# A change to a kernel

A Trainium2 kernel in raw Bass. Each change is traced through the code before it is run; then its result is given, and at the end why.

## The inputs

From the reference program:

~~~python
D_MODEL = 1024
BATCH = 1
SEQ = 512
DEPTH = 1
HEAD_DIM = 64
N_HEADS = 8
N_KV_HEADS = 2
GROUP = N_HEADS // N_KV_HEADS
WINDOW = 128
BLOCK = 128
ATTN_SCALE = HEAD_DIM ** -0.5
ATTN_WIDTH = N_HEADS * HEAD_DIM
KV_WIDTH = N_KV_HEADS * HEAD_DIM
CONV_GROUPS = 8
CONV_WIDTH = CONV_GROUPS * 64
CONV_K = 3
IN_WIDTH = ATTN_WIDTH + 2 * KV_WIDTH + 3 * CONV_WIDTH + 2 * D_MODEL
D_FF = 2816
FFN_CONV_K = 3
NORM_EPS = 1e-5
HEAD_DIM_2 = D_MODEL // 16
NSA_HEADS = 6
NSA_KV_GROUPS = 2
NSA_HPG = NSA_HEADS // NSA_KV_GROUPS
CMP_BLOCK = 32
CMP_STRIDE = 16
CMP_HIDDEN = 2 * HEAD_DIM_2
SLC_BLOCK = 64
SLC_TOPN = 16
WINDOW_2 = 512
NSA_QBLOCK = 64
FORCE_BONUS = 1000.0
NEG_BIG = -1e30
LB_FLOOR = 1e-30
SB_HEADS = 4
SB_QBLOCK = 128
HG_HEADS = 6
HG_KDIM = HEAD_DIM_2
HG_VDIM = HEAD_DIM_2
HG_CHUNK = 64
NUM_BUCKETS = 32
MAX_DISTANCE = 128
D_NSA = NSA_HEADS * HEAD_DIM_2
D_KV = NSA_KV_GROUPS * HEAD_DIM_2
D_SB = SB_HEADS * HEAD_DIM_2
D_HG = HG_HEADS * HG_VDIM
LN_EPS = 1e-5
def setup_inputs(seed=0):
    out = dict(first_inputs(seed))
    for name, value in second_inputs(seed + 1).items():
        if name != "x":
            out[name + "_2"] = value
    return out
def setup_inputs(seed=0):
    import zlib
    import numpy as np
    out = dict(_drawn_inputs(seed))
    spreads = {}
    factors = {'sinks': 8.0,
     'ffn_norm': 3.853,
     'cmp_pos_2': 8.0,
     'w_ck1_2': 5.496,
     'w_ck2_2': 5.618,
     'hg_norm_w_2': 5.923,
     'ln_b_2': 2.667,
     'rel_bias_2': 5.353}
    for name, (base, spread) in spreads.items():
        noise = np.random.default_rng([zlib.crc32(name.encode()), seed]).standard_normal(out[name].shape)
        drawn = base * np.exp(spread * noise) if base else spread * noise
        out[name] = jnp.asarray(drawn.astype(out[name].dtype))
    for name, factor in factors.items():
        out[name] = (out[name] * factor).astype(out[name].dtype)
    return out
~~~

## The kernel

This version passes the check below. Parts that the changes do not touch are left out, as marked.

~~~python
from contextlib import ExitStack
import numpy as np
import concourse.bass as bass
from concourse import mybir
F = mybir.dt.float32
FR = mybir.dt.float32r
U32 = mybir.dt.uint32
ALU = mybir.AluOpType
ACT = mybir.ActivationFunctionType
AX = mybir.AxisListType
P = 128
S = 512
# ... lines 13 to 16 left out
W1 = 0
# ... lines 18 to 27 left out
B2_C, B2_K, B2_Q, B2_V, B2_SQ, B2_SK, B2_Z, N_B2 = 10, 12, 14, 17, 21, 23, 25, 33
# ... lines 29 to 41 left out
C_NTRI = 512
C_LEV = 640
C_ROW = 640 + 1792
C_ONE = C_ROW + 1
C_N = C_ONE + 128
LEVELS = [64, 32, 16, 8, 4, 2, 1]
# ... lines 48 to 57 stand in the diff
                continue
            if isinstance(t, dict):
                t = list(t.values())
            if isinstance(t, list):
# ... lines 62 to 81 stand in the diff
            f(e)
class Bank:
    def __init__(self, ap):
        self.ap, self.free = ap, []
class Banks:
    def __init__(self, banks):
        self.idle = list(banks)
    def get(self):
        return self.idle.pop(0) if self.idle else None
    def give(self, bank, toks):
# ... lines 92 to 138 stand in the diff
    with ctx:
        def sem(name):
# ... lines 141 to 147 stand in the diff
        s_x = [sem(f"s_x{i}") for i in range(4)]
        s_misc = [sem(f"s_m{i}") for i in range(10)]
# ... lines 150 to 156 stand in the diff
        XH = sb("XH", [P, 8, S], FR)
        XL = sb("XL", [P, 8, S], FR)
        H = sb("H", [P, 4, D])
        PPt = sb("PPt", [P, PP_N])
        C = sb("C", [P, C_N])
        RW = sb("RW", [P, R_N])
        st = sb("st", [P, 64])
        ID = C[:, C_ID:C_ID + 128]
# ... lines 165 to 167 left out
        for t in range(4):
            t_x.append(act.dma(H[:, t, :], x[t * P:(t + 1) * P, :], s_x[t], 16))
        act.dma(C[:, :], cst, s_par, 16)
        act.dma(PPt[:, :], pp, s_par, 32)
        t_par = act.dma(RW[:, :], rows.partition_broadcast(P), s_par, 48)
# ... lines 173 to 178 left out
        t_w, t_hi, t_lo, t_used = {}, {}, {}, {}
        def load(i):
            if i < N_SLOTS:
                w = widths[i]
                t_w[i] = sp.dma(raw[i % NR][:, 0:w], wp[i, :, 0:w], s_w[i % NR], 16 * (i // NR + 1),
                                t_hi.get(i - NR), t_lo.get(i - NR))
        def split(i):
# ... lines 186 to 194 stand in the diff
        def slot(i):
            for j in range(i, i + NH):
                if j - NH < 0 or (j - NH) in t_used:
                    split(j)
# ... lines 199 to 206 stand in the diff
            b = yield from take(banks)
            wh, wl = slot(i)
            pe.wait(b.free, None if isinstance(x_tok, dict) else x_tok)
            for k in range(nk):
                if isinstance(x_tok, dict):
                    pe.wait(x_tok[k])
# ... lines 213 to 221 stand in the diff
            banks.give(b, evac(b.ap, tok))
            yield
        def tm(i0, width, nk, evac, Xh=None, Xl=None, x_tok=None, per=2):
            Xh, Xl = Xh or XH, Xl or XL
            bs = []
            for t in range(4):
                bs.append((yield from take(banks)))
            for s0 in range(0, nk, per):
# ... lines 230 to 232 left out
                for t in range(4):
# ... lines 234 to 236 left out
                    for k in ks:
                        if x_tok is not None:
                            pe.wait(x_tok[k])
                        ws = slice((k - s0) * width, (k - s0 + 1) * width)
                        ts = slice(t * P, (t + 1) * P)
# ... lines 242 to 250 stand in the diff
                    if ks[-1] == nk - 1:
                        banks.give(b, evac(t, b.ap, tok))
                    yield
        def drain(g):
            for _ in g:
                pass
        def chain(*gs):
            for g in gs:
                yield from g
        def par(col, n=1):
            return PPt[:, col:col + n]
        def split_out(src, hi, lo, *waits, scale=None, bias=None):
            if scale is not None:
                a = act.do(lambda e: e.activation(hi, src, ACT.Identity, scale=scale), *waits)
                d = dve.do(lambda e: e.scalar_tensor_tensor(lo, src, scale, hi.bitcast(F), ALU.mult, ALU.subtract), a, *waits)
            elif bias is not None:
                a = act.do(lambda e: e.activation(hi, src, ACT.Identity, bias=bias), *waits)
                d = dve.do(lambda e: e.scalar_tensor_tensor(lo, src, bias, hi.bitcast(F), ALU.add, ALU.subtract), a, *waits)
            else:
                a = act.do(lambda e: e.copy(hi, src), *waits)
                d = dve.do(lambda e: e.tensor_tensor(lo, src, hi.bitcast(F), ALU.subtract), a, *waits)
            return [a, d]
        def rms_cols(t_h, base, eps, junk):
            sq = []
            for t in range(4):
                sq.append(act.do(lambda e, t=t: e.activation(junk, H[:, t, :], ACT.Square,
                                                             accum_out=st[:, base + t:base + t + 1]),
                                 t_h[t], sq[-1] if sq else None))
            cs = slice(base, base + 4)
# ... lines 280 to 282 left out
        def to_XT(src, t_src, x_free, gcol=None):
            toks = {}
            for k in range(8):
# ... lines 286 to 293 left out
                toks[k] = split_out(b.ap[:, :], XH[:, k, :], XL[:, k, :], tok, x_free,
                                    scale=None if gcol is None else par(gcol + k))
# ... lines 296 to 339 left out
        def ev_v(t, ps, tok):
            t_v.append(dve.do(lambda e: e.tensor_tensor(V[:, t, :], ps[:, 0:128], RW[:, R_VB:R_VB + 128], ALU.add),
# ... lines 342 to 344 left out
        drain(chain(
            *[fm(i, ev_q(i), x_tok=xt if i == 0 else None) for i in range(4)],
            fm(SLOT_K, ev_k),
# ... lines 348 to 351 left out
        a1 = {"n": 0, "sc": [None] * 3, "pt": [None] * 3, "l": {}, "o": None, "seq": []}
        def attn1(qb, i):
            u = a1["n"] % 3
            a1["n"] += 1
# ... lines 356 to 359 left out
            for j in range(2):
                b = yield from take(banks)
# ... lines 362 to 368 left out
                tt = dve.do(lambda e, j=j, h=h, b=b: e.tensor_tensor_reduce(
                    SC[:, u, j, 0:kn], b.ap[:, 0:kn], band, -0.125, nsink[:, h:h + 1],
                    ALU.add, ALU.min, nm(qb, h)), t_s, t_ns, a1["sc"][u])
                banks.give(b, [tt])
# ... lines 373 to 379 stand in the diff
                for c in range(nb):
                    t_t = pe.do(lambda e, j=j, c=c, b=b: e.transpose(
                        b.ap[:, (j * nb + c) * 128:(j * nb + c + 1) * 128], SC[:, u, j, c * 128:(c + 1) * 128], ID))
# ... lines 383 to 389 stand in the diff
            pe.wait(t_c, t_v[max(qb - 1, 0):qb + 1], bo.free)
            for j in range(2):
                h = i + 4 * j
                for c in range(nb):
                    kb = k0 // 128 + c
                    t_p = pe.do(lambda e, j=j, c=c, h=h, kb=kb: e.matmul(
                        bo.ap[:, h * 64:h * 64 + 64], PT[:, u, (j * nb + c) * 128:(j * nb + c + 1) * 128],
                        V[:, kb, j * 64:j * 64 + 64], start=(c == 0), stop=(c == nb - 1)))
            a1["pt"][u] = t_p
            a1["seq"].append((qb, i))
            assert a1["seq"] == sorted(a1["seq"])
            if i < 3:
                return
            t_l = [a1["l"][qb, h] for h in range(8)]
# ... lines 404 to 414 left out
            b = yield from take(banks)
# ... lines 416 to 426 left out
        def conv_tile(c):
            s = {}
            def ev_cc(ps, tok):
                s["cc"] = act.do(lambda e: e.activation(CA[:, :], ps[:, :], ACT.Identity, bias=par(PP_B + 10 + c)),
                                 tok, cv["a"], t_old)
                return [s["cc"]]
            def ev_cx(ps, tok):
                s["p"] = dve.do(lambda e: e.scalar_tensor_tensor(CB[:, :], ps[:, :], par(PP_B + 14 + c), CA[:, :],
                                                                 ALU.add, ALU.mult), tok, s["cc"], cv["b"])
                cv["a"] = s["p"]
                wc = PP_CW + 3 * c
                y2 = act.do(lambda e: e.activation(CC[:, :], CB[:, :], ACT.Identity, scale=par(wc + 2)), s["p"], cv["c"])
                y1 = dve.do(lambda e: e.scalar_tensor_tensor(CC[:, 1:S], CB[:, 0:S - 1], par(wc + 1), CC[:, 1:S],
                                                             ALU.mult, ALU.add), y2)
                s["y"] = dve.do(lambda e: e.scalar_tensor_tensor(CC[:, 2:S], CB[:, 0:S - 2], par(wc), CC[:, 2:S],
                                                                 ALU.mult, ALU.add), y1)
                return [s["p"]]
            def ev_cb(ps, tok):
                z = dve.do(lambda e: e.scalar_tensor_tensor(CB[:, :], ps[:, :], par(PP_B + 6 + c), CC[:, :],
                                                            ALU.add, ALU.mult), tok, s["y"])
                cv["c"] = z
                t_cv.append(split_out(CB[:, :], CVH[:, c, :], CVL[:, c, :], z, t_old))
                cv["b"] = t_cv[-1]
                return [z]
# ... lines 451 to 457 stand in the diff
            u = n % 2
            s = {}
            def ev_g(j):
                def f(ps, tok):
                    s[j] = act.do(lambda e: e.activation(GA[:, u, j, :], ps[:, :], ACT.Sigmoid,
                                                         bias=par(PP_B + 18 + 8 * j + n)), tok, gaf[u], t_old)
                    return [s[j]]
                return f
            def ev_br(j):
                def f(ps, tok):
                    s[2 + j] = dve.do(lambda e: e.tensor_tensor(GA[:, u, j, :], ps[:, :], GA[:, u, j, :], ALU.mult),
                                      tok, s[j])
                    return [s[2 + j]]
                return f
            i = SLOT_GATE + 3 * n
            yield from fm(i, ev_g(0))
            yield from fm(i + 1, ev_g(1))
            yield from until(lambda: len(t_ath) == 4)
            yield from fm(i + 2, ev_br(0), ATH, ATL, t_ath, 4, 0, last=False)
            yield from fm(i + 2, ev_br(1), CVH, CVL, t_cv, 4, 4)
# ... lines 478 to 484 stand in the diff
                cs = slice(c * 512, c * 512 + 512)
                r = dve.do(lambda e: e.tensor_tensor(H[:, t, cs], ps[:, :], H[:, t, cs], ALU.add), tok, t_x[t],
                           t_xs)
                t_h[t] = [*t_h.get(t, []), r]
# ... lines 489 to 492 left out
        t_pe_wout = t_used[SLOT_WOUT + 7]
        p1.close()
        if dbg == 1:
            sp.dma(out.rearrange("(t p) d -> p t d", p=P), H[:, :, :], s_out, 16, [t_h[t] for t in range(4)])
            sp.wait((s_out, 16))
        if dbg is None or dbg > 1:
            pv = ExitStack()
            OH = sb("OH", [32, S], F, pv)
            RB = sb("RB", [32, 6], F, pv)
            RBB = sb("RBB", [32, 6, P], F, pv)
# ... lines 503 to 506 left out
            sp.dma(OH[:, :], oneh, s_misc[2], 16, t_old)
            t_rb = sp.dma(RB[:, :], relb, s_misc[2], 32)
            t_rbb = dve.do(lambda e: e.tensor_copy(RBB[:, :, :], RB[:, :].rearrange("b (h o) -> b h o", o=1).to_broadcast([32, 6, P])), t_rb)
            v = [dve.do(lambda e: e.memset(VE[:, :, 512:1024], NEG))]
            for h in range(6):
                bk = banks.get()
                tk = pe.do(lambda e, h=h, bk=bk: e.matmul(bk.ap[:, :], RBB[:, h, :], OH[:, :], start=True, stop=True), t_rbb, bk.free)
                v.append(act.do(lambda e, h=h, bk=bk: e.copy(VE[:, h, 0:512], bk.ap[:, :]), tk))
                banks.give(bk, [v[-1]])
            t_v = sp.dma(vec_dram, VE[:, :, :], s_misc[6], 16, v)
# ... lines 517 to 561 left out
            for hf in range(2):
                t_g = {}
                drain(chain(*[up_tile(hf, j) for j in range(11)]))
# ... lines 565 to 580 left out
        if dbg == 2:
            sp.dma(out.rearrange("(t p) d -> p t d", p=P), H[:, :, :], s_out, 16, [t_h[t] for t in range(4)])
            sp.wait((s_out, 16))
        if dbg is None or dbg > 2:
# ... lines 585 to 587 left out
            A = sb("A", [P, 28248], F, p3)
# ... lines 589 to 606 left out
            W1 = region(12216, 2048)
            W2 = region(14264, P)
            PO = region(14392, 32)
            HC = region(14424, 4, 31)
# ... lines 611 to 615 left out
            SQ = region(15064, 2, S)
            SK = region(16088, 2, S)
# ... lines 618 to 636 left out
            O = H
# ... lines 638 to 647 left out
            OML = sm2[:, 3:6]
# ... lines 649 to 665 left out
            base = SLOT_B2
            t_hb, t_hk, t_hq, t_hv, t_g, t_sq, t_sk, t_av = {}, {}, {}, [], [], {}, {}, []
# ... lines 668 to 670 left out
            def ev_f(i):
                def f(ps, tok):
                    u = i % 2
                    hk, hb = HG[:, i, 1, :], HG[:, i, 2, :]
                    a = act.do(lambda e: e.activation(T1[:, u, :], ps[:, :], ACT.Sigmoid), tok, t1f[u])
                    b = act.do(lambda e: e.activation(hk, ps[:, :], ACT.Sigmoid, scale=-1.0), tok)
                    t_hk[i] = dve.do(lambda e: e.tensor_scalar(hk, hk, OML[:, i:i + 1], None, ALU.mult), b, t_lb)
                    c = act.do(lambda e: e.activation(T1[:, u, :], T1[:, u, :], ACT.Ln, bias=LBF[:, i:i + 1],
                                                      scale=OML[:, i:i + 1]), a, t_lb)
                    r = []
                    for q in range(4):
                        cs = slice(q * 128, q * 128 + 128)
                        r.append(dve.do(lambda e, cs=cs: e.tensor_tensor_scan(
                            hb[:, cs], ones, T1[:, u, cs], 0.0, ALU.mult, ALU.add), c, t_one))
# ... lines 685 to 696 stand in the diff
                g = act.do(lambda e: e.activation(HI[:, t, 384:402], ps[:, 384:402], ACT.Sigmoid), tok)
                r = act.do(lambda e: e.copy(HI[:, t, 0:384], ps[:, 0:384]), tok)
                t_hv.append(r)
                t_g.append(g)
                return [r, g]
            def ev_a(t, ps, tok):
                t_av.append(act.do(lambda e: e.copy(AV[:, t, :], ps[:, :]), tok))
# ... lines 704 to 706 left out
            hg = {"ta": None, "t": [None, None], "q1": None, "qu": [None, None], "dex": None}
            c4 = lambda ap: ap.rearrange("p (c t) -> p c t", c=4)
            def hgrn(p):
# ... lines 710 to 714 left out
                x1 = act.do(lambda e: e.activation(T1[:, 1, :], b, ACT.Exp), t_hb[p], hg["t"][1])
                x0 = act.do(lambda e: e.activation(T1[:, 0, :], T1[:, 0, :], ACT.Exp), d)
                s0 = dve.do(lambda e: e.tensor_tensor(DEX[:, 2:3], b[:, 255:256], b[:, 383:384], ALU.add), t_hb[p], hg["dex"])
# ... lines 718 to 723 stand in the diff
                    pe.wait(bk.free, t_hk[p], t_hq[p])
                    for c in range(4):
                        cs = slice(c * 128, c * 128 + 128)
                        tk = pe.do(lambda e, r=r, cs=cs, bk=bk: e.matmul(bk.ap[:, cs], kk_[r, cs], q[r, cs],
                                                                         start=True, stop=True))
                    t_ta[j] = dve.do(lambda e, j=j, bk=bk: e.tensor_tensor(
# ... lines 730 to 736 stand in the diff
                k2 = []
                for m, (blk, col) in enumerate(((0, 4), (1, 5), (0, 6))):
                    k2.append(dve.do(lambda e, m=m, blk=blk, col=col: e.tensor_scalar(
                        K2[:, m, :], K1[:, blk * 128:blk * 128 + 128], DEX[:, col:col + 1], None, ALU.mult), k1, s2, hg["q1"]))
                hg["dex"] = k2
                t_off = []
                def off(half):
                    for j in range(2):
                        r = slice(64 * j, 64 * j + 64)
                        bk = yield from take(banks)
                        pe.wait(bk.free, q1, k1, k2)
                        for m in range(3):
                            ci, cj = PAIRS[3 * half + m]
                            ks = K1[r, ci * 128:ci * 128 + 128] if half == 0 else K2[r, m, :]
                            hg["q1"] = pe.do(lambda e, m=m, ks=ks, r=r, cj=cj, bk=bk: e.matmul(
                                bk.ap[:, m * 128:m * 128 + 128], ks, Q1[r, cj * 128:cj * 128 + 128], start=True, stop=True))
                        a = act.do(lambda e, j=j, bk=bk: e.copy(
                            TA[:, j, 512 + 384 * half:896 + 384 * half], bk.ap[:, 0:384]), hg["q1"], taf, t_hb)
                        banks.give(bk, [a])
                        t_off.append(a)
# ... lines 757 to 774 left out
                def prod(n, m):
                    l, u = LEVELS[n], n % 2
                    for j in range(2):
                        r = slice(64 * j, 64 * j + 64)
                        bk = yield from take(banks)
                        pe.wait(bk.free, m)
                        for c in range(4):
                            tk = pe.do(lambda e, r=r, c=c, bk=bk: e.matmul(
# ... lines 783 to 786 left out
                        dat = bk.ap[:, 0:256].rearrange("p (n l) -> p n l", l=l)
                        t_ta[j] = dve.do(lambda e, o_=o_, msk=msk, dat=dat: e.copy_predicated(o_, msk, dat), tk, t_ta[j])
                        banks.give(bk, [t_ta[j]])
# ... lines 790 to 808 stand in the diff
                    h = 2 * p + j
                    for cj in range(4):
                        src = [(cj, cj * 128)] + [(ci, 512 + 128 * m) for m, (ci, c2_) in enumerate(PAIRS) if c2_ == cj]
                        for z, (ci, col) in enumerate(src):
                            tk = pe.do(lambda e, j=j, h=h, cj=cj, ci=ci, col=col, z=z, n_=len(src): e.matmul(
                                bk.ap[:, (cj * 2 + j) * 64:(cj * 2 + j) * 64 + 64], TA[:, j, col:col + 128],
                                HI[:, ci, h * 64:h * 64 + 64], start=(z == 0), stop=(z == n_ - 1)))
                hg["ta"] = tk
                ov = O[:, :, 640 + 128 * p:768 + 128 * p]
                a = act.do(lambda e: e.copy(ov, bk.ap[:, :].rearrange("p (t c) -> p t c", t=4)), tk, t_x2, t_turned)
                s = act.do(lambda e: e.activation(T1[:, 0, :], bk.ap[:, :], ACT.Square), tk, hg["t"][0])
# ... lines 820 to 826 left out
            def hgrn_norm():
                r = dve.do(lambda e: e.tensor_scalar(RS, RS, 1.0 / 64, 1e-6, ALU.mult, ALU.add), list(t_ohg.values()))
                r = act.do(lambda e: e.activation(RS, RS, ACT.Sqrt), r)
                act.quiet(lambda e: e.preload_act_table_set(LNEXP))
# ... lines 831 to 843 left out
            def stick(h):
# ... lines 845 to 847 left out
                t_spk, t_a, t_cs, zbs = {}, {}, [], {}
                kc = lambda T, kb, c0: T[:, OFF[kb] + c0 - 128 * kb:OFF[kb] + S - 128 * kb]
                def first(kb):
# ... lines 851 to 856 left out
                    tz = pe.do(lambda e: e.matmul(zb.ap[:, cs], SK[r, h // 2, c0:c0 + 128], SQ[r, h // 2, cs],
                                                  start=True, stop=False, skip_group_check=True),
                               zb.free, t_sq[h // 2], t_sk[h // 2])
                    ee = EE[:, w, cs]
                    a = act.do(lambda e: e.activation(ee, zb.ap[:, cs], ACT.Abs), tz, sf["ee"][w], t_hgdone)
                    b = act.do(lambda e: e.activation(ee, ee, ACT.Exp, scale=-1.0), a)
                    c = act.do(lambda e: e.activation(ee, ee, ACT.Ln, bias=1.0), b)
                    sp_ = kc(SPb, kb, c0)
                    d = dve.do(lambda e: e.scalar_tensor_tensor(sp_, zb.ap[:, cs], 0.0, ee, ALU.max, ALU.add),
                               c, sf["sp"], t_hgdone)
                    sf["ee"][w] = d
                    dg = SPb[:, OFF[kb]:OFF[kb] + 128]
                    t_spk[kb] = [d, dve.do(lambda e: e.tensor_tensor(dg, dg, STR, ALU.mult), d)]
                def second(kb):
                    c0 = kb * 128
                    cs = slice(c0, S)
                    zb = zbs[kb]
                    pe.wait(t_spk[kb])
                    sp_, aa = kc(SPb, kb, c0), kc(AA, kb, c0)
                    t_c = pe.do(lambda e: e.matmul(zb.ap[:, cs], C[:, C_NTRI:C_NTRI + 128], sp_,
                                                   start=False, stop=(kb == 3), skip_group_check=True))
                    for k2 in range(kb + 1, 4):
                        c2 = slice(k2 * 128, S)
                        t_c = pe.do(lambda e, k2=k2, c2=c2: e.matmul(zb.ap[:, c2], C[:, C_ONE:C_ONE + 128],
                                                                     kc(SPb, k2, k2 * 128), start=False, stop=(k2 == 3),
                                                                     skip_group_check=True))
                    t_cs.append(t_c)
                    a = act.do(lambda e: e.activation(aa, zb.ap[:, cs], ACT.Exp), t_c, sf["aa"])
                    banks.give(zb, [a])
                    dg = AA[:, OFF[kb]:OFF[kb] + 128]
                    t_a[kb] = [a, dve.do(lambda e: e.tensor_tensor(dg, dg, STR, ALU.mult), a)]
# ... lines 888 to 898 stand in the diff
                ob = sf["o"]
                pe.wait(t_av)
                for qb in range(4):
                    for kb in range(qb + 1):
                        pe.wait(t_a[kb])
                        at = OFF[kb] + 128 * (qb - kb)
                        tk = pe.do(lambda e, qb=qb, kb=kb, at=at: e.matmul(
                            ob.ap[:, (qb * 2 + u) * 64:(qb * 2 + u) * 64 + 64], AA[:, at:at + 128],
                            AV[:, kb, 256 + h * 64:320 + h * 64], start=(kb == 0), stop=(kb == qb)))
                sf["aa"] = tk
                if u == 1:
                    c = 384 + 64 * (h - 1)
                    t_osb.append(act.do(lambda e: e.copy(O[:, :, c:c + 128], ob.ap[:, :].rearrange("p (t c) -> p t c", t=4)),
# ... lines 912 to 918 stand in the diff
                for s in range(2):
                    yield from until(lambda: s in t_src)
# ... lines 921 to 927 left out
                    for g in range(2):
                        bks.append((yield from take(banks)))
                    for half in range(2):
                        for g in range(2):
                            rr = slice(64 * g, 64 * g + 64)
                            pe.wait(bks[g].free, r, w1t)
                            for l in range(16 * half, 16 * half + 16):
                                tk = pe.do(lambda e, rr=rr, l=l, bb=bks[g]: e.matmul(
                                    bb.ap[:, 0:31], W1[rr, (l % 16) * 128:(l % 16) * 128 + 128], BLK[rr, l, :],
                                    start=(l == 0), stop=(l == 31)))
                                if l % 8 == 7:
# ... lines 939 to 952 stand in the diff
                    tk = pe.do(lambda e, g=g: e.matmul(bk.ap[64 * g:64 * g + 64, 0:31], W2[:, 0:64], HC[:, g, :],
                                                       start=True, stop=True))
                a = act.do(lambda e: e.copy(KCT, bk.ap[:, 0:31]), tk)
                banks.give(bk, [a])
                b2 = yield from take(banks)
                pe.wait(b2.free)
                for g in range(2):
                    tk = pe.do(lambda e, g=g: e.matmul(b2.ap[0:31, 64 * g:64 * g + 64], HC[:, 2 + g, :], W2[:, 64:128],
                                                       start=True, stop=True))
                b = act.do(lambda e: e.copy(VC, b2.ap[0:31, 0:128].rearrange("p (g d) -> p g d", g=2)), tk)
                banks.give(b2, [b])
                for qb in range(4):
                    u0 = 415 - 128 * qb
                    n0 = min(31, (512 - u0 + 15) // 16)
                    if n0:
                        mc, ms_ = MC[:, :, qb, 0:n0], M[:, :, u0:u0 + 16 * n0 - 15:16]
                        t_mc.append(dve.do(lambda e, mc=mc, ms_=ms_: e.tensor_copy(mc, ms_), t_M))
                    if n0 < 31:
                        u1 = u0 + 16 * n0 - 512
                        mc, ms_ = MC[:, :, qb, n0:31], ME[:, :, u1:u1 + 16 * (31 - n0) - 15:16]
                        t_mc.append(dve.do(lambda e, mc=mc, ms_=ms_: e.tensor_copy(mc, ms_), t_M))
                t_cmp.extend([a, b])
                yield
# ... lines 976 to 982 stand in the diff
                g, i = h // 3, h % 3
                r = slice(64 * g, 64 * g + 64)
                if br == 0:
                    w, kT, tks = 31, KCT[r, :], t_cmp
                    bias = MC[:, h, qb, :]
                else:
                    w, kT, tks = 128 * qb + 128, NK[r, br - 1, 0:128 * qb + 128], t_nk[br - 1]
                    bias = M[:, h, 384 - 128 * qb:512]
                n = idx(br, qb, h)
                sbk = yield from take(banks)
# ... lines 993 to 995 left out
                tt = dve.do(lambda e: e.tensor_tensor_reduce(sc, sbk.ap[:, 0:w], bias, -0.125, BIG,
                                                             ALU.add, ALU.min, NMn[:, n:n + 1]),
                            ts, t_M, t_mc, fr["sc"][u], t_cmp)
                banks.give(sbk, [tt])
# ... lines 1000 to 1006 stand in the diff
                if br == 0:
                    tp = pe.do(lambda e: e.transpose(tbk.ap[0:31, 0:128], SC2[:, u, 0:31], ID))
                    cp = dve.do(lambda e: e.tensor_copy(PT2[0:31, u, 0:128], tbk.ap[0:31, 0:128]), tp, fr["pt"][u], t_cmp)
                else:
                    for c in range(nb):
                        tp = pe.do(lambda e, c=c: e.transpose(tbk.ap[:, c * 128:c * 128 + 128], SC2[:, u, c * 128:c * 128 + 128], ID))
                    if h % 2:
                        cp = dve.do(lambda e: e.tensor_copy(PT2[:, u, 0:w], tbk.ap[:, 0:w]), tp, fr["pt"][u], t_cmp)
                    else:
# ... lines 1016 to 1022 stand in the diff
                ob = fr["o"]
                pe.wait(cp, t_av)
                for c in range(nb):
                    if br == 0:
                        f = lambda e: e.matmul(ob.ap[:, h * 64:h * 64 + 64], PT2[0:31, u, 0:128], VC[:, g, :], start=True, stop=True)
                    else:
                        vs = AV[:, c, 128 * (br - 1) + 64 * g:128 * (br - 1) + 64 * g + 64]
                        f = lambda e, c=c, vs=vs: e.matmul(ob.ap[:, h * 64:h * 64 + 64], PT2[:, u, c * 128:c * 128 + 128], vs,
                                                           start=(c == 0), stop=(c == nb - 1))
                    tk = pe.do(f)
                fr["pt"][u] = tk
                fr["seq"].append((qb, br, h))
                assert fr["seq"] == sorted(fr["seq"])
                if h < 5:
                    return
                m = idx(br, qb, 0)
                cf = CF[:, m:m + 6]
                a = dve.do(lambda e: e.reciprocal(cf, Ln_[:, m:m + 6]), [t_ex[br, qb, k] for k in range(6)])
                gt = HI[:, qb, 384 + br:402:3]
                a = dve.do(lambda e: e.tensor_tensor(cf, cf, gt, ALU.mult), a, t_g)
                if br == 0 and qb == 0:
# ... lines 1044 to 1047 left out
                if br == 0:
                    t_onsa[qb] = dve.do(lambda e: e.tensor_tensor(ov.rearrange("p (h d) -> p h d", d=64), o3, cb, ALU.mult),
                                        a, tk, t_x2, t_turned)
                    banks.give(ob, [t_onsa[qb]])
                else:
                    w_ = br % 2
# ... lines 1054 to 1071 left out
            def turn(qb, half):
# ... lines 1073 to 1075 left out
                for k in range(4):
                    kt = 4 * half + k
                    tk = pe.do(lambda e, k=k, kt=kt: e.transpose(bk.ap[:, k * 128:k * 128 + 128], O[:, qb, kt * 128:kt * 128 + 128], ID))
                cs = slice(qb * 128, qb * 128 + 128)
                mx = MX[:, half, :].rearrange("p (k t) -> p k t", k=4)
                m = dve.do(lambda e: e.tensor_tensor(mx, bk.ap[:, :].rearrange("p (k t) -> p k t", k=4),
                                                     SZT[:, 4 * half:4 * half + 4, cs], ALU.mult),
                           tk, list(t_sz.values()), mxf[half], t_hgdone)
# ... lines 1084 to 1090 left out
            pool.dma(W2, w2c, s_misc[3], 16, w2_after)
            t_po = pool.dma(PO, posT, s_misc[3], 32)
            t_w1 = pool.dma(W1, w1c[0, :, :], s_misc[4], 16)
            row = lambda off_: vec_dram.offset + off_
            pool.dma(M, bass.AP(tensor=vec_dram.tensor, offset=row(127), ap=[[6 * 1024 - 1, P], [1024, 6], [1, 512]]),
                     s_misc[7], 16, t_v)
            t_M = pool.dma(ME, bass.AP(tensor=vec_dram.tensor, offset=row(127 + 512), ap=[[6 * 1024 - 1, P], [1024, 6], [1, 384]]),
                           s_misc[7], 32)
# ... lines 1099 to 1103 left out
            drain(chain(*[fm(base + B2_HGF + i, ev_f(i), x_tok=xt if i == 0 else None) for i in range(3)],
                        *[fm(base + B2_HGQ + i, ev_copy(HG[:, i, 0, :], t_hq, i)) for i in range(3)],
                        tm(base + B2_HGI, 402, 8, ev_b)))
            hg["t"] = [t1f[0], t1f[1]]
            act.quiet(lambda e: e.preload_act_table_set(LNEXP))
            def hg_end():
                yield from hgrn_norm()
                t_hgdone.extend([hg["ta"], hg["t"], hg["qu"], hg["dex"], hg["q1"]])
            sides.add([lambda p=p: hgrn(p) for p in range(3)] + [hg_end] + [lambda h=h: stick(h) for h in range(4)], 1)
            sides.add([compress], 1)
            sides.run(chain(*[fm(base + B2_C + i, ev_copy(SRC[:, i, :], t_src, i)) for i in range(2)],
# ... lines 1115 to 1129 stand in the diff
            t_end = [nsa_done, t_onsa[3], t_mt, fr["ot"], fr["sc"], fr["pt"]]
            t_Y = pool.dma(Y, x2_dram.rearrange("(t p) d -> p t d", p=P), s_misc[9], 16, t_end)
            t_ln = pool.dma(LN, brow[1:3, :].partition_broadcast(P), s_misc[1], 16)
# ... lines 1133 to 1135 left out
            def ev_out(c):
                def f(t, ps, tok):
                    hs = Y[:, t, c * 512:c * 512 + 512]
                    y = dve.do(lambda e: e.scalar_tensor_tensor(hs, hs, 2.0 ** 0.25, ps[:, :], ALU.mult, ALU.add), tok, t_Y)
                    s = dve.do(lambda e: e.bn_stats(bst[:, 12 * t + 6 * c:12 * t + 6 * c + 6], hs), y)
                    t_y[t] = [*t_y.get(t, []), y, s]
                    if c == 1:
# ... lines 1143 to 1151 left out
                        sp.dma(out[t * P:(t + 1) * P, :], yt, s_out, 16 * (t + 1), a)
# ... lines 1153 to 1156 left out
            sp.wait((s_out, 64))
# ... lines 1158 to 1160 left out
        def _(e):
            sp.play(e)
        @block.tensor
        def _(e):
            pe.play(e)
        @block.scalar
        def _(e):
            act.play(e)
        @block.vector
        def _(e):
            dve.play(e)
        @block.gpsimd
        def _(e):
# ... lines 1174 to 1197 left out
def kernel(**inputs):
# ... lines 1199 to 1226 left out
        slots.append(np.concatenate([fm_slot(wa, cs), fm_slot(wc, cs)], axis=1))
# ... lines 1228 to 1237 left out
    (nq, nkc, nvc, nks, nvs, nkw, nvw, ng, nz, sq, sk, sv, sz, hq, hf_, hi_, hz, _) = o
# ... lines 1239 to 1270 left out
    w1c = np.stack([a[n][0][hh * 1024:hh * 1024 + 1024].reshape(16, 64, P).transpose(1, 0, 2).reshape(64, 2048)
                    for n in ("w_ck1_2", "w_cv1_2") for hh in range(2)])
    w1c = np.concatenate([w1c, w1c], axis=1)
    w2c = np.concatenate([a["w_ck2_2"][0], a["w_cv2_2"][0]], axis=1)
    posT = np.ascontiguousarray(np.concatenate([a["cmp_pos_2"][0].T] * 2, axis=0))
    arrays = dict(wp=wp, x=a["x"][0], pp=pp, cst=cst, rows=rows, brow=brow, relb=a["rel_bias_2"], oneh=oneh,
                  w1c=w1c, w2c=w2c, posT=posT)
# ... lines 1278 to 1284 left out
~~~

## The check

Each version is built for the chip and then run in the instruction-level simulator with its race detector on. The run must end, and the outputs must be finite and agree with the reference within bounds. A version can fail by a data race, a semaphore race, a deadlock, NaN or inf, wrong values, a read of memory that it has not written, or a refusal by the build. The simulator fills memory that was never written with NaN and refuses most reads of bytes that still belong to an earlier tile. The race detector takes semaphore waits and drains, with what follows from them, as order. Queue order serves between TensorE's matmuls and transposes, except in the row-tile case below; on another engine it does not order a compute instruction's write after an earlier compute instruction's read, whatever the distance. It also counts as data races, when nothing orders them, two engines on one PSUM bank and 32-partition quadrant, reads included; two matmuls from different row tiles of one tiling mode into one bank and quadrant; and two Pool instructions in which different Q7 cores both read or both write the same 16 partitions, the cores being counted from each operand's start partition. A wait on an engine's compute instruction covers its earlier compute instructions. Most reads of SBUF or PSUM bytes last written under another tensor's name are refused, padding included.

## Change 1, to the kernel above

~~~diff
--- before.py
+++ after.py
@@ -48,10 +48,11 @@
 R_VB = 0
 R_SINK = 128
 R_N = 136
-RATE = (1.0, 1.0)
+SLACK = 3.0
 class Queue:
-    def __init__(self, sem):
+    def __init__(self, sem, us, when):
         self.sem, self.count, self.items, self.seen = sem, 0, [], {}
+        self.us, self.when, self.now = us, when, 0.0
     def wait(self, *toks):
         for t in toks:
             if t is None:
@@ -62,20 +63,25 @@
                 self.wait(*t)
                 continue
             sem, value = t
+            self.now = max(self.now, self.when[sem.name, value])
             if self.seen.get(sem.name, 0) < value:
                 self.seen[sem.name] = value
                 self.items.append(lambda e, sem=sem, value=value: e.wait_ge(sem, value))
-    def do(self, fn, *waits):
+    def do(self, fn, *waits, us=None):
         self.wait(*waits)
         self.count += 1
         self.items.append(lambda e: fn(e).then_inc(self.sem, 1))
+        self.now += us or self.us
+        self.when[self.sem.name, self.count] = self.now + 0.2
         return (self.sem, self.count)
-    def quiet(self, fn, *waits):
+    def quiet(self, fn, *waits, us=None):
         self.wait(*waits)
+        self.now += us or self.us
         self.items.append(fn)
-    def dma(self, out, in_, sem, value, *waits):
+    def dma(self, out, in_, sem, value, *waits, us=4.0):
         self.wait(*waits)
         self.items.append(lambda e: e.dma_start(out, in_).then_inc(sem, 16))
+        self.when[sem.name, value] = self.now + us
         return (sem, value)
     def play(self, e):
         for f in self.items:
@@ -92,47 +98,58 @@
         bank.free = toks
         self.idle.append(bank)
 def take(banks):
-    while True:
-        b = banks.get()
-        if b is not None:
-            return b
-        yield
+    yield from until(lambda: banks.idle)
+    return banks.get()
 def until(cond):
     while not cond():
-        yield
+        yield cond
+def leaves(toks):
+    if toks is None:
+        return []
+    if isinstance(toks, dict):
+        toks = list(toks.values())
+    if isinstance(toks, list):
+        return [x for t in toks for x in leaves(t)]
+    return [toks]
 class Sides:
-    def __init__(self):
-        self.turns = []
+    def __init__(self, pe, others, when):
+        self.pe, self.others, self.when, self.lanes = pe, others, when, []
     def add(self, makers, depth):
-        lane = (list(makers), [])
-        for _ in range(depth):
-            self.start(lane)
-        return lane
-    def start(self, lane):
-        if lane[0]:
-            g = lane[0].pop(0)()
-            lane[1].append(g)
-            self.turns.append((lane, g))
-    def step(self):
-        if not self.turns:
+        self.lanes.append((list(makers), [], depth))
+    def ready_at(self, need):
+        if callable(need):
+            return 0.0 if need() else None
+        return max([self.when[s.name, v] for s, v in leaves(need)], default=0.0)
+    def step(self, force=False):
+        best = None
+        for makers, active, depth in self.lanes:
+            while active and active[0][0] is None:
+                active.pop(0)
+            while makers and len(active) < depth:
+                active.append([makers.pop(0)(), None])
+            for a in active:
+                if a[0] is not None:
+                    r = self.ready_at(a[1])
+                    if r is not None and (best is None or r < best[0] and best[0] > self.pe.now):
+                        best = (r, a)
+        if best is None or (best[0] > self.pe.now and not force):
             return False
-        lane, g = self.turns.pop(0)
         try:
-            next(g)
-            self.turns.append((lane, g))
+            best[1][1] = next(best[1][0])
         except StopIteration:
-            lane[1].remove(g)
-            self.start(lane)
+            best[1][0] = None
         return True
-    def run(self, main, rate=1.0):
-        owed = 0.0
+    def run(self, main, slack):
+        before = -1.0
         for _ in main:
-            owed += rate
-            while owed >= 1.0 and self.step():
-                owed -= 1.0
-            owed = min(owed, 1.0)
+            stuck = self.pe.now == before
+            while max(q.now for q in self.others) < self.pe.now + slack and self.step():
+                stuck = False
+            if stuck:
+                assert self.step(True)
+            before = self.pe.now
     def finish(self):
-        while self.step():
+        while self.step(True):
             pass
 def program(nc, wp, x, pp, cst, rows, brow, relb, oneh, w1c, w2c, posT, out, dbg=None):
     ctx = ExitStack()
@@ -141,7 +158,9 @@
             return ctx.enter_context(nc.semaphore(name))
         def sb(name, shape, dt=F, c=ctx):
             return c.enter_context(nc.sbuf_tensor(name, shape, dt))
-        pe, act, dve, pool, sp = (Queue(sem("q_" + n)) for n in ("pe", "act", "dve", "pool", "sp"))
+        when = {}
+        pe, act, dve, pool, sp = (Queue(sem("q_" + n), us, when) for n, us in (
+            ("pe", 0.12), ("act", 0.7), ("dve", 0.6), ("pool", 0.5), ("sp", 0.1)))
         NR = NH = 3
         s_w = [sem(f"s_w{i}") for i in range(NR)]
         s_par = sem("s_par")
@@ -150,7 +169,7 @@
         s_out = sem("s_out")
         psum = [ctx.enter_context(nc.psum_tensor(f"ps{i}", [P, S], F)) for i in range(8)]
         banks = Banks([Bank(p) for p in psum])
-        sides = Sides()
+        sides = Sides(pe, (act, dve), when)
         raw = [sb(f"raw{i}", [P, 1024]) for i in range(NR)]
         whi = [sb(f"whi{i}", [P, 1024], FR) for i in range(NH)]
         wlo = [sb(f"wlo{i}", [P, 1024], FR) for i in range(NH)]
@@ -186,9 +205,9 @@
             if i < N_SLOTS and i not in t_hi:
                 w = widths[i]
                 r, h, lo = raw[i % NR][:, 0:w], whi[i % NH][:, 0:w], wlo[i % NH][:, 0:w]
-                t_hi[i] = act.do(lambda e: e.copy(h, r), t_w[i], t_used.get(i - NH))
+                t_hi[i] = act.do(lambda e: e.copy(h, r), t_w[i], t_used.get(i - NH), us=1.1)
                 t_lo[i] = dve.do(lambda e: e.tensor_tensor(lo, r, h.bitcast(F), ALU.subtract),
-                                 t_hi[i], t_used.get(i - NH))
+                                 t_hi[i], t_used.get(i - NH), us=1.1)
                 load(i + NR)
         for i in range(NR):
             load(i)
@@ -199,8 +218,8 @@
             pe.wait(t_hi[i], t_lo[i])
             return whi[i % NH], wlo[i % NH]
         def mm3(out_, ah, al, bh, bl, start, stop_):
-            pe.quiet(lambda e: e.matmul(out_, ah, bh, start=start, stop=False))
-            pe.quiet(lambda e: e.matmul(out_, ah, bl, start=False, stop=False))
+            pe.quiet(lambda e: e.matmul(out_, ah, bh, start=start, stop=False), us=0.21)
+            pe.quiet(lambda e: e.matmul(out_, ah, bl, start=False, stop=False), us=0.21)
             return lambda e: e.matmul(out_, al, bh, start=False, stop=stop_)
         def fm(i, evac, Xh=None, Xl=None, x_tok=None, nk=8, wk=0, last=True):
             Xh, Xl = Xh or XH, Xl or XL
@@ -213,9 +232,9 @@
                 cs = slice((wk + k) * P, (wk + k + 1) * P)
                 f = mm3(b.ap[:, :], wh[:, cs], wl[:, cs], Xh[:, k, :], Xl[:, k, :], k == 0, k == nk - 1)
                 if k == nk - 1:
-                    tok = pe.do(f)
+                    tok = pe.do(f, us=0.21)
                 else:
-                    pe.quiet(f)
+                    pe.quiet(f, us=0.21)
                     yield
             if last:
                 t_used[i] = tok
@@ -242,9 +261,9 @@
                         f = mm3(b.ap[:, 0:width], Xh[:, k, ts], Xl[:, k, ts], wh[:, ws], wl[:, ws],
                                 k == 0, k == nk - 1)
                         if k == ks[-1]:
-                            tok = pe.do(f)
+                            tok = pe.do(f, us=0.21 * width / 512)
                         else:
-                            pe.quiet(f)
+                            pe.quiet(f, us=0.21 * width / 512)
                             yield
                     if t == 3:
                         t_used[i] = tok
@@ -373,7 +392,7 @@
                 a1["l"][qb, h] = act.do(lambda e, j=j, h=h: e.activation(
                     SC[:, u, j, 0:kn], SC[:, u, j, 0:kn], ACT.Exp, bias=nm(qb, h), scale=-1.0,
                     accum_out=ls(qb, h)), tt)
-            yield
+            yield [a1["l"][qb, i], a1["l"][qb, i + 4]]
             b = yield from take(banks)
             pe.wait(b.free, a1["l"][qb, i], a1["l"][qb, i + 4])
             for j in range(2):
@@ -383,7 +402,8 @@
             a1["sc"][u] = t_t
             t_c = dve.do(lambda e, b=b: e.tensor_copy(PT[:, u, 0:w], b.ap[:, 0:w]), t_t, a1["pt"][u])
             banks.give(b, [t_c])
-            yield
+            yield t_c
+            yield from until(lambda: len(a1["seq"]) == qb * 4 + i)
             if i == 0:
                 a1["o"] = yield from take(banks)
             bo = a1["o"]
@@ -451,7 +471,7 @@
             i = SLOT_CONV + 3 * c
             return chain(fm(i, ev_cc), fm(i + 1, ev_cx), fm(i + 2, ev_cb))
         sides.add([lambda qb=qb, i=i: attn1(qb, i) for qb in range(4) for i in range(4)], 3)
-        sides.run(chain(*[conv_tile(c) for c in range(4)]), 0.85)
+        sides.run(chain(*[conv_tile(c) for c in range(4)]), SLACK)
         t_m = {}
         gaf = [None, None]
         def merge_tile(n):
@@ -478,7 +498,7 @@
             a = dve.do(lambda e: e.tensor_tensor(GA[:, u, 0, :], GA[:, u, 0, :], GA[:, u, 1, :], ALU.add), s[2], s[3])
             t_m[n] = split_out(GA[:, u, 0, :], MH[:, n, :], ML[:, n, :], a, t_old)
             gaf[u] = t_m[n]
-        sides.run(chain(*[merge_tile(n) for n in range(8)]), 1)
+        sides.run(chain(*[merge_tile(n) for n in range(8)]), SLACK)
         t_h = {}
         def ev_wout(c):
             def f(t, ps, tok):
@@ -685,12 +705,12 @@
                     t1f[u] = t_hb[i] = r
                     return [a, b]
                 return f
-            def ev_copy(dst, store, key, scale=None):
+            def ev_copy(dst, store, key, scale=None, after=()):
                 def f(ps, tok):
                     if scale is None:
-                        store[key] = act.do(lambda e: e.copy(dst, ps[:, :]), tok)
+                        store[key] = act.do(lambda e: e.copy(dst, ps[:, :]), tok, *after)
                     else:
-                        store[key] = act.do(lambda e: e.mul(dst, ps[:, :], scale), tok)
+                        store[key] = act.do(lambda e: e.mul(dst, ps[:, :], scale), tok, *after)
                     return [store[key]]
                 return f
             def ev_b(t, ps, tok):
@@ -718,6 +738,7 @@
                 s1 = dve.do(lambda e: e.tensor_copy(DEX[:, 0:2], c4(b)[:, 1:3, 127]), t_hb[p], hg["dex"])
                 s2 = act.do(lambda e: e.activation(DEX[:, 4:7], DEX[:, 0:3], ACT.Exp), s0, s1)
                 t_ta = [None, None]
+                yield [t_hk[p], t_hq[p]]
                 for j in range(2):
                     r = slice(64 * j, 64 * j + 64)
                     bk = yield from take(banks)
@@ -730,7 +751,6 @@
                         c4(TA[:, j, 0:512]), c4(bk.ap[:, :]),
                         ID.rearrange("p (o t) -> p o t", o=1).to_broadcast([P, 4, 128]), ALU.mult), tk, taf, t_hb)
                     banks.give(bk, [t_ta[j]])
-                yield
                 q1 = dve.do(lambda e: e.tensor_tensor(Q1, q, T1[:, 1, :], ALU.mult), x1, t_hq[p], hg["q1"])
                 k1 = dve.do(lambda e: e.tensor_tensor(K1, kk_, T1[:, 0, :], ALU.mult), x0, t_hk[p], hg["q1"])
                 hg["t"] = [k1, q1]
@@ -790,19 +810,19 @@
                     hg["qu"][u] = tk
                 xs, ms = {}, {}
                 xs[0] = prep(0)
-                yield
+                yield [q1, k1, k2]
                 yield from off(0)
                 xs[1] = prep(1)
                 ms[0] = mult(0, xs[0])
-                yield
                 yield from off(1)
                 for n in range(len(LEVELS)):
                     if n + 2 < len(LEVELS):
                         xs[n + 2] = prep(n + 2)
                     if n + 1 < len(LEVELS):
                         ms[n + 1] = mult(n + 1, xs[n + 1])
+                    yield ms[n]
                     yield from prod(n, ms[n])
-                    yield
+                yield [t_ta, t_off]
                 bk = yield from take(banks)
                 pe.wait(bk.free, t_ta, t_off, t_hv)
                 for j in range(2):
@@ -888,11 +908,12 @@
                 for kb in (3, 2, 1, 0):
                     yield from first(kb)
                     if kb < 3:
+                        yield t_spk[kb + 1]
                         second(kb + 1)
-                    yield
+                yield t_spk[0]
                 second(0)
                 sf["sp"] = t_cs
-                yield
+                yield t_a
                 if u == 0:
                     sf["o"] = yield from take(banks)
                     pe.wait(sf["o"].free)
@@ -912,7 +933,7 @@
                                         tk, t_x2, t_turned))
                     banks.give(ob, [t_osb[-1]])
                 yield
-            t_cmp = []
+            t_cmp, t_mc = [], []
             def compress():
                 w1t = t_w1
                 t_hc, done = [], None
@@ -939,14 +960,15 @@
                                     yield
                         i = 2 * s + half + 1
                         if i < 4:
-                            w1t = pool.dma(W1, w1c[i, :, :], s_misc[4], 16 * (i + 1), tk)
+                            w1t = pool.dma(W1, w1c[i, :, :], s_misc[4], 16 * (i + 1), tk, us=6.0)
+                            yield w1t
                     for g in range(2):
                         t_hc.append(act.do(lambda e, s=s, g=g, bb=bks[g]: e.activation(
                             HC[:, 2 * s + g, :], bb.ap[:, 0:31], ACT.Gelu_apprx_tanh), tk))
                         banks.give(bks[g], [t_hc[-1]])
                     act.quiet(lambda e: e.preload_act_table_set(LNEXP))
                     done = tk
-                    yield
+                yield t_hc
                 bk = yield from take(banks)
                 pe.wait(bk.free, t_hc)
                 for g in range(2):
@@ -976,7 +998,6 @@
             idx = lambda br, qb, h: (br * 4 + qb) * 6 + h
             fr = {"sc": [None] * DEP, "pt": [None] * DEP, "n": 0, "ot": [None, None], "o": None, "seq": []}
             t_ex, t_onsa, nsa_done = {}, {}, []
-            t_mc = []
             def inst(qb, br, h):
                 u = fr["n"] % DEP
                 fr["n"] += 1
@@ -1000,7 +1021,7 @@
                 ex = act.do(lambda e: e.activation(sc, sc, ACT.Exp, bias=NMn[:, n:n + 1], scale=-1.0,
                                                    accum_out=Ln_[:, n:n + 1]), tt)
                 t_ex[br, qb, h] = ex
-                yield
+                yield ex
                 nb = max(w // 128, 1)
                 tbk = yield from take(banks)
                 pe.wait(tbk.free, ex)
@@ -1016,7 +1037,8 @@
                         cp = act.do(lambda e: e.copy(PT2[:, u, 0:w], tbk.ap[:, 0:w]), tp, fr["pt"][u], t_cmp)
                 fr["sc"][u] = tp
                 banks.give(tbk, [cp])
-                yield
+                yield cp
+                yield from until(lambda: len(fr["seq"]) == (qb * 3 + br) * 6 + h)
                 if h == 0:
                     fr["o"] = yield from take(banks)
                     pe.wait(fr["o"].free)
@@ -1115,15 +1137,15 @@
                             *[fm(base + B2_K + i, ev_copy(NK[:, i, :], t_nk, i)) for i in range(2)],
                             *[fm(base + B2_Q + i, ev_copy(NQ[:, i, :], t_nq, i)) for i in range(3)],
                             tm(base + B2_V, 512, 8, ev_a),
-                            until(lambda: len(t_cmp) > 0)), RATE[0])
+                            until(lambda: len(t_cmp) > 0)), SLACK)
             sides.add([lambda a=(qb, br, h): inst(*a) for qb in range(4) for br in range(3) for h in range(6)], DEP)
             sides.add([lambda a=(qb, h): turn(*a) for qb in range(4) for h in range(2)], 2)
             def z_tile(n):
                 yield from until(lambda: n // 3 in t_ohg)
                 yield from fm(base + B2_Z + n, ev_z(n))
-            sides.run(chain(*[fm(base + B2_SQ + i, ev_copy(SQ[:, i, :], t_sq, i, 0.125)) for i in range(2)],
-                            *[fm(base + B2_SK + i, ev_copy(SK[:, i, :], t_sk, i)) for i in range(2)],
-                            *[z_tile(n) for n in range(8)]), RATE[1])
+            sides.run(chain(*[fm(base + B2_SQ + i, ev_copy(SQ[:, i, :], t_sq, i, 0.125, [t_mc])) for i in range(2)],
+                            *[fm(base + B2_SK + i, ev_copy(SK[:, i, :], t_sk, i, None, [t_mc])) for i in range(2)],
+                            *[z_tile(n) for n in range(8)]), SLACK)
             main_done.append(True)
             t_zmain.append(t_used[base + B2_Z + 7])
             sides.finish()
~~~

### Trace

Step 1. Hunks in order.
- `RATE` becomes `SLACK`. `Queue` gains `us`, `when` and `now`, a model clock kept at trace time.
- `wait`, `do`, `quiet` and `dma` update that clock. The emitted lambdas and semaphore values are unchanged.
- `take` and `until` now yield conditions. `leaves` is new. `Sides` picks a ready generator rather than taking turns.
- `when` is created, and `Sides(pe, (act, dve), when)` receives it. `split`, `mm3`, `fm` and `tm` pass costs.
- `attn1`: yields tokens, plus an `until` on `len(a1["seq"])`. It touches SC, PT and bank `a1["o"]`.
- `ev_copy` gains `after`. `hgrn`, `stick` and `compress` have yields moved. `t_mc` is defined earlier.
- `inst`: token yields and an `until` on `len(fr["seq"])`. The SQ/SK copies wait on `t_mc`.

Step 2. The clock lookup. `self.when[sem.name, value]` raises KeyError if a token was never recorded. `do` stores `(q_x, count)` and returns that same pair. `dma` stores `(sem.name, value)` and returns the same value. The hand-made tokens visible are `sp.wait((s_out, 64))` and the debug `(s_out, 16)`. The first follows `sp.dma(out[...], s_out, 16 * (t + 1))` with t = 3, so key 64 exists. `self.now += us or self.us` is sound for None.

Step 3. Can a reordered trace deadlock the chip? Every wait uses a token returned by an earlier `do` or `dma`, so each edge runs from an earlier traced instruction to a later one. Each queue plays in traced order. Whatever order `Sides` picks, that graph has no cycle. What remains is a stall of the tracer, or an assertion in it.

Step 4. Tracer stall. `ready_at` returns 0.0 for a true condition, None for a false one, and for tokens the maximum of `when`. A plain `yield` gives `leaves(None) == []` and 0.0. Tokens are tuples, which are not callable, and `leaves` returns them as a single item. `[t_ta, t_off]`, the dict `t_a` and `[t_hk[p], t_hq[p]]` all flatten. `t_hk` and `t_hq` were filled by the `drain` before `sides.add`, so there is no missing key.

Step 5. `assert self.step(True)` in `run`. It fires only if `pe.now` did not change since the last main yield and no side is ready. In `fm`, k = 0 adds 0.63 us before the yield, k = 4 likewise, and k = 7 does `pe.do` before the final yield. `tm` adds cost before each yield too. So `stuck` means main is inside an `until`. Main waits for `t_cmp`: compress needs only `s in t_src` (filled by the C tiles) and banks. Main waits for `n // 3 in t_ohg`: the hgrn lane needs only banks and tokens already present. Main waits for `len(t_ath) == 4`: attn1 needs banks and its turn.

Step 6. Banks, eight in all. In the first phase-3 run `tm` holds 4, compress holds 2, and hgrn holds one at a time, which makes 7. Can stick join there with two `zbs`? It needs `t_sq[h // 2]`, which is filled only in the second run; lines 845 to 847 are left out, but reading that key earlier would be an error for the old order as well as this one. In the second run main holds 1, stick holds 2 `zbs` or, later, 1 `sf["o"]` kept from head u = 0 (3 at worst), and `fr["o"]` is 1. Total 5, leaving three for the short takes. No bank is starved.

Step 7. Order inside a lane. `a1["n"]` is taken at a generator's first `next`. Fresh entries have need None, so r = 0.0, and the first one in the list wins over later ones. Starts are therefore in order. First trips: (0,0) u=0, (0,1) u=1, (0,2) u=2. (0,3) is appended only once the head is finished, because only `active[0]` is popped. So slot u = 0 is reused after instance 0 has set both `a1["sc"][0]` and `a1["pt"][0]`. A middle trip, n = 7, follows 4 in the same way; the last, n = 15, u=0, follows 12. The DVE write to SC waits `a1["sc"][u]`, and PT waits `a1["pt"][u]`.

Step 8. Could instances reach the `bo` matmuls out of order and break the sorted assertion? `until(lambda: len(a1["seq"]) == qb * 4 + i)`: (0,1) needs 1, (1,2) needs 6, (3,3) needs 15. The list grows only after the matmuls. While (1,0) waits in `take` for `a1["o"]` the length stays 4, so (1,1) cannot use the old bank. In `inst`, (qb,br,h) = (0,1,0) needs 6 and (3,2,5) needs 71, which matches the sorted list. The window includes the head, so the required one is always active.

Step 9. The tail of i = 3. It takes a bank after line 414, so (qb+1,0) may run meanwhile and replace `a1["o"]`. The next tail is four instances on and the window is three, so two tails never overlap. Lines 404 to 414 and 416 to 426 are left out; the code visible before them uses the local `bo`.

Step 10. hgrn. The yield now precedes the j loop. The lane has depth 1, so `hg["t"]`, `hg["q1"]` and `hg["dex"]` are touched by no other generator meanwhile. `prep(n+2)` and `mult(n+1)` still precede `prod(n)`, so `hg["qu"][u]` is read in the same sequence as before. Does main write T1 in the gap? Only `ev_f` does, and it is drained earlier.

Step 11. stick. `yield t_spk[kb + 1]` for kb = 2 reads `t_spk[3]`, set by `first(3)`; for kb = 0 it reads `t_spk[1]`. `second` then waits it on PE anyway. The open group in `zb` is in a bank that is not idle, so no other `start` clears its bits there.

Step 12. compress. `yield w1t` sits between the halves with both banks held. The reload of W1 waits `tk`, the last read on PE, and the next half does `pe.wait(..., w1t)`. Are the s_misc[4] increments 32, 48 and 64 ordered? Each is issued after matmuls that waited on the previous value. Gelu and the table preload remain adjacent with no yield between them.

Step 13. SQ and SK. The ACT writes now wait `*after`, which is `t_mc`. Is the list filled by then? The first run ends only when `len(t_cmp) > 0`, and `t_cmp.extend` follows every `t_mc.append`. `after=[t_mc]` unpacks to the list, which `wait` accepts. If ME shares those bytes (its region line is left out), the DVE reads are ordered before the writes.

Step 14. Scratch used by several lanes. NSA writes to SC2 and PT2 wait `t_cmp`; EE, SPb and MX wait `t_hgdone`. stick runs after `hg_end` in its lane, so its list is filled. turn's start condition is left out; it must already cover a complete `O[:, qb, :]`. Here turn would be the way for an early, unordered read to appear, and no printed line shows one.

Step 15. Weighing. Emitted instructions keep their token waits, and apart from the added wait of the SQ and SK copies on `t_mc` only the interleaving moves. No added operand or memory is illegal. The riskiest new access is the reuse of SC/PT slots and the shared output bank under the free choice of generator. It is closed by the head-only pop in `step` and the `until` on the sequence length. The remaining doubt is a reuse that only the old interleaving happened to order, in unseen lines. The forecast is that the version passes.

Verdict before the run: it passes the check (chance of passing: 81 in 100).

### Result

The version passed the check.

## Why change 1 passed

A near version failed with a data race:

~~~text
RaceCondition: Single-core race (core 0)
WRITE(A) without proper synchronization with prior op READ(A) which is DVE instruction #647, but this WRITE is only synchronized with DVE instructions through #643.
Prior Instruction I-9178 : DVE TensorCopy out=[dt.float32@A_set+9295:[[28248, 128], [124, 6], [1, 24]]] in=[dt.float32@A_set+14575:[[28248, 128], [16, 144]]]  update:S[q_dve]++1
Current Instruction I-7323 : ACT Activation wait:S[q_pe]>=805 out=[dt.float32@A_set+15064:[[28248, 128], [1, 512]]] in=[dt.float32@ps6_set:[[512, 128], [1, 512]], 0, 0.125, 0] func=ActivationFunctionType.Identity  update:S[q_act]++1
~~~

From that version to this one:

~~~diff
--- before.py
+++ after.py
@@ -706,10 +706,10 @@
                     return [a, b]
                 return f
-            def ev_copy(dst, store, key, scale=None):
+            def ev_copy(dst, store, key, scale=None, after=()):
                 def f(ps, tok):
                     if scale is None:
-                        store[key] = act.do(lambda e: e.copy(dst, ps[:, :]), tok)
+                        store[key] = act.do(lambda e: e.copy(dst, ps[:, :]), tok, *after)
                     else:
-                        store[key] = act.do(lambda e: e.mul(dst, ps[:, :], scale), tok)
+                        store[key] = act.do(lambda e: e.mul(dst, ps[:, :], scale), tok, *after)
                     return [store[key]]
                 return f
@@ -934,5 +934,5 @@
                     banks.give(ob, [t_osb[-1]])
                 yield
-            t_cmp = []
+            t_cmp, t_mc = [], []
             def compress():
                 w1t = t_w1
@@ -999,5 +999,4 @@
             fr = {"sc": [None] * DEP, "pt": [None] * DEP, "n": 0, "ot": [None, None], "o": None, "seq": []}
             t_ex, t_onsa, nsa_done = {}, {}, []
-            t_mc = []
             def inst(qb, br, h):
                 u = fr["n"] % DEP
@@ -1145,6 +1144,6 @@
                 yield from until(lambda: n // 3 in t_ohg)
                 yield from fm(base + B2_Z + n, ev_z(n))
-            sides.run(chain(*[fm(base + B2_SQ + i, ev_copy(SQ[:, i, :], t_sq, i, 0.125)) for i in range(2)],
-                            *[fm(base + B2_SK + i, ev_copy(SK[:, i, :], t_sk, i)) for i in range(2)],
+            sides.run(chain(*[fm(base + B2_SQ + i, ev_copy(SQ[:, i, :], t_sq, i, 0.125, [t_mc])) for i in range(2)],
+                            *[fm(base + B2_SK + i, ev_copy(SK[:, i, :], t_sk, i, None, [t_mc])) for i in range(2)],
                             *[z_tile(n) for n in range(8)]), SLACK)
             main_done.append(True)
~~~

The weakest place is where `SQ` and `SK` are written over the bias table that `compress` reads. `SQ = region(15064, 2, S)` and `SK = region(16088, 2, S)` cover 15064 to 17111 of `A`. In the near version's message, the DVE copy with shape `[16, 144]` starts at 14575 and reaches 14575 + 16·143 = 16863. Its 6 by 24 output fits the `ME` copy at `qb` = 0, where `n0` = 7, 31 − 7 = 24 and `u1` = 15, so `ME` begins at 14560.

There the ACT write to 15064 waited only on its matmul (`q_pe` >= 805). That gave order with DVE through #643, while the read is #647. Main leaves its first run on `len(t_cmp) > 0`, so the `SQ` projection is traced right after those copies, and nothing else made PE or ACT wait for them.

This version passes `[t_mc]` as `after`, and both branches of `ev_copy` wait on it. `t_cmp.extend([a, b])` follows every `t_mc.append`, so the list is full by then. The rule comes from the check and the message: a write on another engine needs a wait that covers the earlier read.

The kernel before the change has no such wait either. Order gained through other tokens in its interleaving likely protected it; no printed line shows which.

The trace in hindsight. The forecast was right. Step 13 decided it: it found the added wait, showed the list full before use, and named `ME` as the possible sharer. It left the overlap as an "If", because the region line is left out; the near version's message supplies the addresses. Step 15 ranked the SC/PT slots and the shared output bank as riskiest, although the near version broke at `SQ` over `ME`. Steps 6, 9 and 14 leaned on left-out lines: the start of `stick`, the tail of `attn1`, and the start condition of `turn`. The pass settles these three for the simulator's schedule and checks only; a chip is not run.

To carry over. When a change lets the tracer interleave work more freely, compare region offsets for reused bytes and check that each overwrite waits on the last readers of the old contents, since order that came only from the former interleaving may vanish.
